# A change to a kernel

A Trainium2 kernel in raw Bass. Each change is traced through the code before it is run; then its result is given, and at the end why.

## The inputs

From the reference program:

~~~python
D_MODEL = 1024
BATCH = 1
SEQ = 256
DEPTH = 1
HEAD_DIM = 64
NSA_HEADS = 8
NSA_GROUPS = 2
NSA_HPG = NSA_HEADS // NSA_GROUPS
CMP_LEN = 32
CMP_STRIDE = 16
CMP_HIDDEN = 256
SEL_BLOCK = 64
SEL_TOPN = 16
WINDOW = 512
SB_HEADS = 8
Q_BLOCK = 128
ROPE_THETA = 10000.0
PEER_HEADS = 8
PEER_NKEYS = 128
PEER_N_EXPERTS = PEER_NKEYS * PEER_NKEYS
PEER_QDIM = 256
PEER_TOPK = 16
PEER_CHUNK = 128
EPS = 1e-6
NEG = -1e30
NSA_W = NSA_HEADS * HEAD_DIM
KV_W = NSA_GROUPS * HEAD_DIM
SB_W = SB_HEADS * HEAD_DIM
IN_WIDTH = NSA_W + 6 * KV_W + 3 * NSA_HEADS + 3 * SB_W + 2 * D_MODEL
kernel_name = "hybrid_nsa_stickbreaking_peer_block"
_drawn_inputs = setup_inputs
def setup_inputs(seed: int = 0) -> dict:
    key = jax.random.key(seed)
    ks = jax.random.split(key, 20)
    f = jnp.float32
    nrm = lambda k, shape, sc: jax.random.normal(k, shape, f) * sc
    L = DEPTH
    return {
        "x": nrm(ks[0], (BATCH, SEQ, D_MODEL), 1.0),
        "norm1_g": 1.0 + nrm(ks[1], (L, D_MODEL), 0.02),
        "w_in": nrm(ks[2], (L, D_MODEL, IN_WIDTH), D_MODEL ** -0.5),
        "q_norm_g": 1.0 + nrm(ks[3], (L, HEAD_DIM), 0.02),
        "k_norm_g": 1.0 + nrm(ks[4], (L, 3, HEAD_DIM), 0.02),
        "cmp_pos_k": nrm(ks[5], (L, CMP_LEN, HEAD_DIM), 0.1),
        "cmp_pos_v": nrm(ks[6], (L, CMP_LEN, HEAD_DIM), 0.1),
        "cmp_k_w1": nrm(ks[7], (L, CMP_LEN * HEAD_DIM, CMP_HIDDEN), (CMP_LEN * HEAD_DIM) ** -0.5),
        "cmp_k_w2": nrm(ks[8], (L, CMP_HIDDEN, HEAD_DIM), CMP_HIDDEN ** -0.5),
        "cmp_v_w1": nrm(ks[9], (L, CMP_LEN * HEAD_DIM, CMP_HIDDEN), (CMP_LEN * HEAD_DIM) ** -0.5),
        "cmp_v_w2": nrm(ks[10], (L, CMP_HIDDEN, HEAD_DIM), CMP_HIDDEN ** -0.5),
        "w_branch_nsa": nrm(ks[11], (L, NSA_W, D_MODEL), NSA_W ** -0.5),
        "w_branch_sb": nrm(ks[12], (L, SB_W, D_MODEL), SB_W ** -0.5),
        "w_out": nrm(ks[13], (L, D_MODEL, D_MODEL), D_MODEL ** -0.5),
        "norm2_g": 1.0 + nrm(ks[14], (L, D_MODEL), 0.02),
        "peer_w_query": nrm(ks[15], (L, D_MODEL, PEER_HEADS * PEER_QDIM), D_MODEL ** -0.5),
        "peer_subkeys": nrm(ks[16], (L, 2, PEER_NKEYS, PEER_QDIM // 2), (PEER_QDIM // 2) ** -0.5),
        "peer_u": nrm(ks[17], (L, PEER_N_EXPERTS, D_MODEL), D_MODEL ** -0.5),
        "peer_v": nrm(ks[18], (L, PEER_N_EXPERTS, D_MODEL), 0.5),
    }
def setup_inputs(seed=0):
    import zlib
    import numpy as np
    out = dict(_drawn_inputs(seed))
    spreads = {}
    factors = {'q_norm_g': 4.612, 'k_norm_g': 5.526, 'cmp_pos_k': 2.995}
    for name, (base, spread) in spreads.items():
        noise = np.random.default_rng([zlib.crc32(name.encode()), seed]).standard_normal(out[name].shape)
        drawn = base * np.exp(spread * noise) if base else spread * noise
        out[name] = __import__('jax').numpy.asarray(drawn.astype(out[name].dtype))
    for name, factor in factors.items():
        out[name] = (out[name] * factor).astype(out[name].dtype)
    return out
~~~

## The kernel

This version passes the check below. Parts that the changes do not touch are left out, as marked.

~~~python
from contextlib import ExitStack
import numpy as np
import concourse.bass as bass
from concourse import mybir
F32 = mybir.dt.float32
F32R = mybir.dt.float32r
U32 = mybir.dt.uint32
ALU = mybir.AluOpType
ACT = mybir.ActivationFunctionType
AXX = mybir.AxisListType.X
P = 128
D = 1024
T = 256
TB = T // P
KT = D // P
HD = 64
NH = 8
NG = 2
NC_ = (T - 32) // 16 + 1
CL = 32
CH = 256
TOPK = 16
NK = 128
NBLK = 128
EPS = 1e-6
NEG = -1e30
SCALE = 0.125
T_KC, T_VC = 0, 1
T_KV, T_Q = 2, 6
T_W1K, T_W1V = 10, 14
T_QSB, T_KSB = 18, 22
T_VSB = 26
T_GATE = 30
T_BR = 46
T_WQ = 62
N_PRE = 78
N_ALL = N_PRE + 2 * NBLK
RING = 4
SPLIT = 3
UNROLL = 12
ROUTER = 62
NGRP = T // 4
HALF = NBLK // 2
EARLY = 7
TILES_KEYS, TILES_PAIRS = 14, 25
TILES_NUMBERS = ROUTER - 2 - TILES_KEYS - TILES_PAIRS
PARAMS = dict(g1=8, g2=8, qg=64, kgc=64, kgs=128, posk=16, posv=16, w2k=128, w2v=128, subk=256, gw=192)
CONSTS = dict(cos=128, sin=128, cosc=64, sinc=64, tri=128, ones=128, mask=384 + 2 * NC_, msb=384, hasc=1)
KEPT = dict(ident=128, iota=128, iota16=16)
def offsets(table):
    out, at = {}, 0
# ... lines 52 to 55 left out
PAR, NPAR = offsets(PARAMS)
CST, NCST = offsets(CONSTS)
KEP, NKEP = offsets(KEPT)
def build(nc, x_d, wpre_d, u_d, v_d, par_d, cst_d, kep_d, out_d):
    with ExitStack() as ctx:
        def sb(name, shape, dt=F32):
            return ctx.enter_context(nc.sbuf_tensor(name, shape, dt))
        def sem(name):
            return ctx.enter_context(nc.semaphore(name))
        bank = [ctx.enter_context(nc.psum_tensor(f"bank{i}", [P, 512], F32)) for i in range(8)]
        u_bank = (bank[4], bank[5], bank[3])
        big = sb("big", [P, NBLK * T])
# ... lines 68 to 89 left out
        at = [0]
        def carve(n, start=None):
            if start is not None:
                at[0] = start
            a = at[0]
            at[0] += n
            assert at[0] <= NBLK * T
            return big[:, a:a + n]
# ... lines 98 to 100 left out
        def pv(k):
            a, n = PAR[k]
            return par[:, a:a + n]
        def cv_(k):
            a, n = CST[k]
            return cst[:, a:a + n]
        ident = kep[:, KEP["ident"][0]:KEP["ident"][0] + P]
        iota = kep[:, KEP["iota"][0]:KEP["iota"][0] + P]
        iota16 = kep[:, KEP["iota16"][0]:KEP["iota16"][0] + 16]
        xs = carve(TB * D).rearrange("p (b d) -> p b d", b=TB)
# ... lines 111 to 114 left out
        nrm_n, nrm_a, nrm_b, nrm_q, nrm_c = carve(512), carve(512), carve(512), carve(512), carve(128)
        qrot = carve(1024).rearrange("p (b c) -> p b c", b=2)
        krdup = carve(1024).rearrange("p (b s c) -> p b s c", b=2, s=4)
        kcd = carve(256)
        vsw = carve(512).rearrange("p (b c) -> p b c", b=2)
        vcs = carve(128)
        qT = carve(1024).rearrange("p (a t) -> p a t", a=4)
        kT = carve(1024).rearrange("p (a t) -> p a t", a=4)
        kcT = carve(32).rearrange("p (g c) -> p g c", g=2)
        qsbT = carve(1024).rearrange("p (a t) -> p a t", a=4)
        ksbT = carve(1024).rearrange("p (a t) -> p a t", a=4)
        vsb = carve(1024).rearrange("p (b c) -> p b c", b=2)
# ... lines 127 to 130 left out
        ggate = carve(48).rearrange("p (h c) -> p h c", c=6)
        sm = carve(2 * 828).rearrange("p (q c) -> p q c", q=2)
        att = carve(2 * 32).rearrange("p (q c) -> p q c", q=2)
        pT = carve(1024)
        sbt = carve(5 * 384).rearrange("p (k c) -> p k c", k=5)
        gates_at = at[0]
        gates = carve(4096).rearrange("p (a t) -> p a t", a=16)
        stok = big[:, gates_at:gates_at + 960]
        oT = carve(2048).rearrange("p (a t) -> p a t", a=8)
# ... lines 140 to 162 left out
        tile_used = sem("tile_used")
        dve_step = sem("dve_step")
        act_step = sem("act_step")
        N = {}
        def S(name):
            if name not in N:
                N[name] = sem(name)
            return N[name]
        def is_split(n):
            return not T_W1K <= n < T_W1V + 4
        def splits(n):
            return n - min(max(n - T_W1K, 0), 8)
# ... lines 175 to 179 left out
        def branch_tile(i):
            return T_BR + max(2 * i - 1, 0)
        def out_tile(i):
            return T_BR + min(2 * i + 2, 15)
        def mix_splits(i):
            first = branch_tile(i) + SPLIT
            return range(first, first + (1 if i == 0 else 3 if i == 7 else 2))
# ... lines 187 to 199 left out
        def _(sp):
            for b in range(TB):
                sp.dma_start(h[:, b, :], x_d[b * P:(b + 1) * P, :]).then_inc(x_in[b], 16)
            sp.dma_start(kep[:, :], kep_d).then_inc(kep_in, 16)
            sp.dma_start(par, par_d).then_inc(small_in, 16)
            sp.dma_start(cst, cst_d).then_inc(small_in, 16)
            def load(slot, src):
                sp.dma_start(raw[:, slot, :], src).then_inc(loaded[slot], 16)
            for n in range(RING):
                load(n, wpre_d[n])
            for n in range(RING, T_W1V + 4 + RING):
                if is_split(n - RING):
                    sp.wait_ge(lo_done, splits(n - RING + 1))
                else:
                    sp.wait_ge(tile_used, n - RING + 1)
                load(n % RING, wpre_d[n])
            def stream(src, first, at_, count):
                def one(i, j):
                    sp.wait_ge(lo_done, i * UNROLL + splits(first + at_ + j - RING + 1))
                    load((first + at_ + j) % RING,
                         src[bass.ds(i * UNROLL + (at_ + j), 1)].rearrange("a p c -> (a p) c"))
                each_tile(sp, count, one)
            begin = T_W1V + 4 + RING
            stream(wpre_d, 0, begin, T_WQ + 8 - begin)
            sp.wait_ge(S("h_sum"), 2 * TB)
            for b in range(TB):
                sp.dma_start(out_d[b * P:(b + 1) * P, :], h[:, b, :]).then_inc(S("h_saved"), 16)
            stream(wpre_d, 0, T_WQ + 8, N_PRE - T_WQ - 8)
            stream(u_d, N_PRE, 0, NBLK)
            stream(v_d, N_PRE + NBLK, 0, HALF)
            sp.wait_ge(S("h_saved"), 16 * TB)
            sp.wait_ge(tile_used, N_PRE + NBLK + T // 32)
            for b in range(TB):
                sp.dma_start(h[:, b, :], out_d[b * P:(b + 1) * P, :]).then_inc(S("h_back"), 16)
            stream(v_d, N_PRE + NBLK, HALF, HALF)
            for b in range(TB):
                for f in range(2):
                    c = slice(f * 512, (f + 1) * 512)
                    sp.wait_ge(S("out_ready"), 2 * b + f + 1)
                    sp.dma_start(out_d[b * P:(b + 1) * P, c], h[:, b, c]).then_inc(S("stored"), 16)
            sp.wait_ge(S("stored"), 32 * TB)
        @block.tensor
        def _(pe):
            def need(n):
                pe.wait_ge(hi_done, splits(n + 1))
                pe.wait_ge(lo_done, splits(n + 1))
            def tposed(n, out, x_ready=None):
                need(n)
                s = n % SPLIT
                for k in range(KT):
                    if x_ready is not None:
                        pe.wait_ge(S("xlo_ready"), x_ready + k + 1)
                    xh, xl = (xhi[:, k, :], xlo[:, k, :]) if n < T_WQ else (xqh[k], xql[k])
                    wh, wl = hi[:, s, k * P:(k + 1) * P], lo[:, s, k * P:(k + 1) * P]
                    pe.matmul(out, wh, xh, start=(k == 0), stop=False)
                    pe.matmul(out, wh, xl, start=False, stop=False)
                    m = pe.matmul(out, wl, xh, start=False, stop=(k == KT - 1))
                m.then_inc(tile_used, 1)
            def normal(n, i, outs):
                need(n)
                s = n % SPLIT
                for b in range(TB):
                    for kk in range(2):
                        k = 2 * i + kk
                        wh, wl = hi[:, s, kk * 512:kk * 512 + 512], lo[:, s, kk * 512:kk * 512 + 512]
                        xh, xl = xhi[:, k, b * P:(b + 1) * P], xlo[:, k, b * P:(b + 1) * P]
                        pe.matmul(outs[b], xh, wh, start=(k == 0), stop=False)
                        pe.matmul(outs[b], xh, wl, start=False, stop=False)
                        m = pe.matmul(outs[b], xl, wh, start=False, stop=(k == KT - 1))
                m.then_inc(tile_used, 1)
# ... lines 270 to 366 left out
            def scores(hh):
                r0, a, g = 64 * (hh % 2), hh // 2, hh // 4
                r = slice(r0, r0 + HD)
                if hh == 0:
                    pe.wait_ge(S("qkT_out"), 4)
                    pe.wait_ge(S("kcT_out"), 1)
                else:
                    pe.wait_ge(S("masked"), hh)
                for br, o in ((0, bank[4]), (1, bank[5])):
                    k = kT[r, 2 * br + g, :]
                    pe.matmul(o[:, 0:P], qT[r, a, 0:P], k[:, 0:P], start=True, stop=True)
                    m = pe.matmul(o[:, P:384], qT[r, a, P:T], k[:, 0:T], start=True, stop=True)
                for b in range(TB):
                    m = pe.matmul(bank[4][:, 384 + NC_ * b:384 + NC_ * (b + 1)], qT[r, a, b * P:(b + 1) * P],
                                  kcT[r, g, 0:NC_], start=True, stop=True)
                m.then_inc(S("scores"), 1)
            def sticks(hh):
                r0, a = 64 * (hh % 2), hh // 2
                r = slice(r0, r0 + HD)
                if hh == 0:
                    pe.wait_ge(S("qksb_out"), 4)
                    pe.wait_ge(S("vsb_out"), 1)
                else:
                    pe.wait_ge(S("x_ready"), hh)
                pe.matmul(bank[2][:, 0:T], ksbT[r, a, 0:P], qsbT[r, a, :], start=True, stop=True)
                m = pe.matmul(bank[2][:, T:384], ksbT[r, a, P:T], qsbT[r, a, P:T], start=True, stop=True)
                m.then_inc(S("z_ready"), 1)
            def gate_tile(g):
                if g >= 2:
                    pe.wait_ge(S("gate_exp"), g - 1)
                else:
                    pe.wait_ge(S("vsb_out"), 2)
                tposed(T_GATE + g, bank[g % 2][:, 0:T])
            pe.wait_ge(S("vc_out"), 1)
            pe.wait_ge(S("kcrot"), 1)
            for i in range(4):
                normal(T_VSB + i, i, [bank[2][:, :], bank[1][:, :]])
                if i == 0:
                    scores(0)
            sticks(0)
            for hh in range(NH):
                r0, a, g = 64 * (hh % 2), hh // 2, hh // 4
                gate_tile(2 * hh)
                pe.wait_ge(S("probs"), hh + 1)
                if hh == 0:
                    pe.wait_ge(S("qksb_out"), 4)
                else:
                    pe.wait_ge(S("pT_out"), 2 * hh)
                    pe.wait_ge(S("cmpT_out"), hh)
                    pe.wait_ge(S("osb_out"), hh)
                q = hh % 2
                for br in range(2):
                    for c in range(3):
                        m = pe.transpose(bank[6 + br][:, c * P:(c + 1) * P],
                                         sm[:, q, 414 * br + c * P:414 * br + (c + 1) * P], ident)
                m.then_inc(S("pT"), 1)
                for b in range(TB):
                    m = pe.transpose(bank[3][0:NC_, b * P:(b + 1) * P],
                                     sm[:, q, 384 + NC_ * b:384 + NC_ * (b + 1)], ident)
                m.then_inc(S("cmpT"), 1)
                if hh + 1 < NH:
                    scores(hh + 1)
                pe.wait_ge(S("l_masked"), hh + 1)
                L = sbt[:, 1, :]
                pe.matmul(bank[2][:, 0:T], cv_("tri"), L[:, 0:T], start=True, stop=False)
                pe.matmul(bank[2][:, P:T], cv_("ones"), L[:, T:384], start=False, stop=True)
                m = pe.matmul(bank[2][:, T:384], cv_("tri"), L[:, T:384], start=True, stop=True)
                m.then_inc(S("after"), 1)
                if hh + 1 < NH:
                    gate_tile(2 * hh + 1)
                    sticks(hh + 1)
                pe.wait_ge(S("pT_out"), 2 * hh + 2)
                pe.wait_ge(S("cmpT_out"), hh + 1)
                o = bank[3][r0:r0 + HD, 0:T]
                for br in range(2):
                    vcol = slice((2 * br + g) * HD, (2 * br + g + 1) * HD)
                    p0 = 384 * br
                    pe.matmul(o, vsw[:, 0, vcol], pT[:, p0:p0 + T], start=(br == 0), stop=False)
                    pe.matmul(o[:, P:T], vsw[:, 1, vcol], pT[:, p0 + T:p0 + 384], start=False, stop=False)
                m = pe.matmul(o, vcs[0:NC_, g * HD:(g + 1) * HD], pT[0:NC_, 768:1024], start=False, stop=True)
                m.then_inc(S("onsa"), 1)
                pe.wait_ge(S("a_ready"), hh + 1)
                o = bank[3][r0:r0 + HD, T:2 * T]
                vcol = slice(hh * HD, (hh + 1) * HD)
                pe.matmul(o, vsb[:, 0, vcol], sbt[:, 4, 0:T], start=True, stop=False)
                m = pe.matmul(o[:, P:T], vsb[:, 1, vcol], sbt[:, 4, T:384], start=False, stop=True)
                m.then_inc(S("osb"), 1)
            gate_tile(2 * NH - 1)
            def branch(i):
                n = branch_tile(i)
                if i == 0:
                    pe.wait_ge(S("masked"), NH)
                if i >= 2:
                    pe.wait_ge(S("mrg_read"), i - 1)
                need(n)
                s = n % SPLIT
                for br in range(2):
                    if i == 0:
                        pe.wait_ge(S("oT_split"), br + 1)
                    out = bank[4 + i % 2][:, br * T:(br + 1) * T]
                    for k in range(4):
                        c0 = (br * 4 + k) * P
                        wh, wl = hi[:, s, c0:c0 + P], lo[:, s, c0:c0 + P]
                        pe.matmul(out, wh, ohi[br][:, k, :], start=(k == 0), stop=False)
                        pe.matmul(out, wh, olo[br][:, k, :], start=False, stop=False)
                        m = pe.matmul(out, wl, ohi[br][:, k, :], start=False, stop=(k == 3))
                m.then_inc(tile_used, 1)
# ... lines 474 to 528 left out
            def loop_need(i, n):
                pe.wait_ge(hi_done, i * UNROLL + splits(n + 1))
                pe.wait_ge(lo_done, i * UNROLL + splits(n + 1))
# ... lines 532 to 564 left out
            def g_and_u(i, j):
                g_group(i, j, 0)
                u_tile(i, j, HALF)
# ... lines 568 to 603 left out
        def _(act):
            own = [0]
            def link(ins):
                own[0] += 1
                ins.then_inc(act_step, 1)
                act.wait_ge(act_step, own[0])
            def split_hi(n):
                act.wait_ge(loaded[n % RING], 16 * (n // RING + 1))
                if n >= SPLIT:
                    act.wait_ge(tile_used, slot_user(n) + 1)
                act.activation(hi[:, n % SPLIT, :], raw[:, n % RING, :], ACT.Copy).then_inc(hi_done, 1)
            def squares(b):
                act.activation(xs[:, b, :], h[:, b, :], ACT.Square, accum_out=st[:, b:b + 1]).then_inc(S("sq"), 1)
# ... lines 617 to 627 left out
            LN_EXP, GELU = "natural_log_exp_and_others", "gelu_apprx_tanh_and_others"
# ... lines 629 to 707 left out
            def softplus(hh):
                act.wait_ge(S("z_ready"), hh + 1)
                if hh:
                    act.wait_ge(S("z_read"), hh)
                sp_ = sbt[:, 2, :]
                link(act.activation(sp_, bank[2][:, 0:384], ACT.Abs))
                link(act.activation(sp_, sp_, ACT.Exp, scale=-1.0))
                act.activation(sp_, sp_, ACT.Ln, bias=1.0).then_inc(S("softplus"), 1)
            def gate_exp(g):
                act.wait_ge(tile_used, T_GATE + g + 1)
                act.activation(gates[:, g, :], bank[g % 2][:, 0:T], ACT.Exp,
                               scale=-1.0).then_inc(S("gate_exp"), 1)
            def exps(hh):
                q = hh % 2
                act.wait_ge(S("negmax"), hh + 1)
                for c, (c0, w_) in enumerate(((0, P), (P, T), (414, P), (414 + P, T), (384, NC_), (384 + NC_, NC_))):
                    x_ = sm[:, q, c0:c0 + w_]
                    m = act.activation(x_, x_, ACT.Exp, bias=att[:, q, 6 + c:7 + c], scale=SCALE,
                                       accum_out=att[:, q, 12 + c:13 + c])
                m.then_inc(S("exped"), 1)
            def osb_out(hh):
                r0, a = 64 * (hh % 2), hh // 2
                act.wait_ge(S("osb"), hh + 1)
                act.activation(oT.rearrange("p (k a) t -> p k a t", k=2)[r0:r0 + HD, :, a, :],
                               bank[3][r0:r0 + HD, :].rearrange("p (k t) -> p k t", k=2), ACT.Copy).then_inc(S("osb_out"), 1)
            exps(0)
            split_hi(31)
            split_hi(32)
            act.wait_ge(tile_used, T_VSB + 4)
            act.activation(vsb[:, 0, :], bank[2][:, :], ACT.Copy).then_inc(S("vsb_out"), 1)
            act.activation(vsb[:, 1, :], bank[1][:, :], ACT.Copy).then_inc(S("vsb_out"), 1)
            softplus(0)
            for hh in range(NH):
                split_hi(T_GATE + 2 * hh + 3)
                act.wait_ge(S("pT"), hh + 1)
                if hh:
                    act.wait_ge(S("onsa"), hh)
                for br in range(2):
                    act.activation(pT[:, 384 * br:384 * (br + 1)], bank[6 + br][:, 0:384],
                                   ACT.Copy).then_inc(S("pT_out"), 1)
                gate_exp(2 * hh)
                act.wait_ge(S("x_ready"), hh + 1)
                act.activation(sbt[:, 0, :], sbt[:, 0, :], ACT.Exp).then_inc(S("x_exp"), 1)
                if hh + 1 < NH:
                    exps(hh + 1)
                    osb_out(hh)
                    softplus(hh + 1)
                    split_hi(T_GATE + 2 * hh + 4)
                    gate_exp(2 * hh + 1)
            osb_out(NH - 1)
            act.wait_ge(S("osb_out"), NH)
            act.activation(ohi[0], oT[:, 0:4, :], ACT.Copy).then_inc(S("oT_hi"), 1)
            act.wait_ge(tile_used, T_GATE + 16)
            act.activation(ohi[1], oT[:, 4:8, :], ACT.Copy).then_inc(S("oT_hi"), 1)
            split_hi(T_GATE + 2 * NH + 2)
# ... lines 763 to 896 left out
        def _(dve):
            own = [0]
            def link(ins):
                own[0] += 1
                ins.then_inc(dve_step, 1)
                dve.wait_ge(dve_step, own[0])
            def split_lo(n):
                dve.wait_ge(hi_done, splits(n + 1))
                dve.tensor_tensor(lo[:, n % SPLIT, :], raw[:, n % RING, :], hi[:, n % SPLIT, :].bitcast(F32),
                                  ALU.subtract).then_inc(lo_done, 1)
# ... lines 907 to 982 left out
            def heads(ap_, nh):
                return ap_.rearrange("p (a d) -> p a d", a=nh)
            def per_slot(tab, p_, rep):
                return tab.unsqueeze(2).broadcast_to([p_, tab.shape[1], rep, HD])
# ... lines 987 to 1050 left out
            def mask_scores(hh):
                q = hh % 2
                dve.wait_ge(S("scores"), hh + 1)
                if hh >= 2:
                    dve.wait_ge(S("cmpT"), hh - 1)
                dve.tensor_tensor(sm[:, q, 0:414], bank[4][:, 0:414], cv_("mask"), ALU.add)
                dve.tensor_tensor(sm[:, q, 414:798], bank[5][:, 0:384], cv_("mask")[:, 0:384],
                                  ALU.add).then_inc(S("masked"), 1)
                dve.wait_ge(S("masked"), hh + 1)
                both = sm[:, q, :].rearrange("p (r c) -> p r c", c=414)
                mx = att[:, q, 0:4].rearrange("p (r b) -> p r b", b=2)
                dve.tensor_reduce(mx[:, :, 0:1], both[:, :, 0:P], AXX, ALU.max)
                dve.tensor_reduce(mx[:, :, 1:2], both[:, :, P:384], AXX, ALU.max)
                link(dve.tensor_reduce(att[:, q, 4:6], sm[:, q, 384:414].rearrange("p (b c) -> p b c", b=2), AXX, ALU.max))
                dve.tensor_scalar(att[:, q, 6:12], att[:, q, 0:6], -SCALE, None, ALU.mult).then_inc(S("negmax"), 1)
            def stick_logs(hh):
                dve.wait_ge(S("softplus"), hh + 1)
                if hh:
                    dve.wait_ge(S("a_ready"), hh)
                dve.scalar_tensor_tensor(sbt[:, 0, :], bank[2][:, 0:384], 0.0, sbt[:, 2, :], ALU.max, ALU.add)
                dve.scalar_tensor_tensor(sbt[:, 3, :], bank[2][:, 0:384], 0.0, sbt[:, 2, :], ALU.min,
                                         ALU.subtract).then_inc(S("z_read"), 1)
            def normalise(hh):
                q = hh % 2
                dve.wait_ge(S("exped"), hh + 1)
                link(dve.reciprocal(att[:, q, 18:24], att[:, q, 12:18]))
                link(dve.tensor_tensor(att[:, q, 18:24], att[:, q, 18:24], ggate[:, hh, :], ALU.mult))
                for c, (c0, w_) in enumerate(((0, P), (P, T), (414, P), (414 + P, T), (384, NC_), (384 + NC_, NC_))):
                    x_ = sm[:, q, c0:c0 + w_]
                    m = dve.tensor_scalar(x_, x_, att[:, q, 18 + c:19 + c], None, ALU.mult)
                m.then_inc(S("probs"), 1)
            mask_scores(0)
            split_lo(30)
            normalise(0)
            split_lo(31)
            split_lo(32)
            stick_logs(0)
            for hh in range(NH):
                split_lo(T_GATE + 2 * hh + 3)
                dve.wait_ge(S("cmpT"), hh + 1)
                if hh:
                    dve.wait_ge(S("onsa"), hh)
                dve.tensor_copy(pT[0:NC_, 768:1024], bank[3][0:NC_, 0:T]).then_inc(S("cmpT_out"), 1)
                if hh + 1 < NH:
                    mask_scores(hh + 1)
                dve.wait_ge(S("after"), hh + 1)
                dve.tensor_tensor(sbt[:, 0, :], sbt[:, 3, :], bank[2][:, 0:384], ALU.add).then_inc(S("x_ready"), 1)
                if hh + 1 < NH:
                    normalise(hh + 1)
                    stick_logs(hh + 1)
                    split_lo(T_GATE + 2 * hh + 4)
            for br in range(2):
                dve.wait_ge(S("oT_hi"), br + 1)
                dve.tensor_tensor(olo[br], oT[:, 4 * br:4 * br + 4, :], ohi[br].bitcast(F32),
                                  ALU.subtract).then_inc(S("oT_split"), 1)
# ... lines 1106 to 1305 left out
        def _(pool):
            for hh in range(NH):
                pool.wait_ge(S("z_read"), hh + 1)
                if hh:
                    pool.wait_ge(S("after"), hh)
                pool.tensor_tensor(sbt[:, 1, :], sbt[:, 0, :], cv_("msb"), ALU.mult).then_inc(S("l_masked"), 1)
                pool.wait_ge(S("x_exp"), hh + 1)
                if hh:
                    pool.wait_ge(S("osb"), hh)
                pool.tensor_tensor(sbt[:, 4, :], sbt[:, 0, :], cv_("msb"), ALU.mult).then_inc(S("a_ready"), 1)
            def xn_lo(k):
                pool.wait_ge(S("xn_hi"), k + 1)
                pool.tensor_tensor(xlo[:, k, :], xn[:, k % 2, :], xhi[:, k, :].bitcast(F32),
                                   ALU.subtract).then_inc(S("xn_lo"), 1)
# ... lines 1320 to 1382 left out
    at = 0
# ... lines 1384 to 1388 left out
    def stationary(w):
        return w.reshape(KT, P, -1, P).transpose(2, 1, 0, 3).reshape(-1, P, 1024)
    def moving(w):
        return w.reshape(4, 2, P, 512).transpose(0, 2, 1, 3).reshape(4, P, 1024)
    def compress(w):
        return w.reshape(4, 4, P, CH).transpose(0, 2, 1, 3).reshape(4, P, 1024)
    bn, bs, wo = a["w_branch_nsa"][0], a["w_branch_sb"][0], a["w_out"][0]
    both = np.concatenate([bn, bs], 0)
    br = stationary(both)
# ... lines 1398 to 1409 left out
    def put(name, x):
        at, n = PAR[name]
        par[:, at:at + n] = x
# ... lines 1413 to 1427 left out
    def put(name, x):
        at, n = CST[name]
        cst[:, at:at + n] = x
# ... lines 1431 to 1456 left out
def kernel(**inputs):
# ... lines 1458 to 1464 left out
    args = [nc.dram_tensor(k, x.shape, mybir.dt.from_np(x.dtype), kind="ExternalInput").ap() for k, x in arrays.items()]
    args.append(nc.dram_tensor("out_d", (T, D), F32, kind="ExternalOutput").ap())
# ... lines 1467 to 1470 left out
~~~

## The check

Each version is built for the chip and then run in the instruction-level simulator with its race detector on. The run must end, and the outputs must be finite and agree with the reference within bounds. A version can fail by a data race, a semaphore race, a deadlock, NaN or inf, wrong values, a read of memory that it has not written, or a refusal by the build. The simulator fills memory that was never written with NaN and refuses most reads of bytes that still belong to an earlier tile. The race detector takes semaphore waits and drains, with what follows from them, as order. Queue order serves between TensorE's matmuls and transposes, except in the row-tile case below; on another engine it does not order a compute instruction's write after an earlier compute instruction's read, whatever the distance. It also counts as data races, when nothing orders them, two engines on one PSUM bank and 32-partition quadrant, reads included; two matmuls from different row tiles of one tiling mode into one bank and quadrant; and two Pool instructions in which different Q7 cores both read or both write the same 16 partitions, the cores being counted from each operand's start partition. A wait on an engine's compute instruction covers its earlier compute instructions. Most reads of SBUF or PSUM bytes last written under another tensor's name are refused, padding included.

## Change 1, to the kernel above

~~~diff
--- before.py
+++ after.py
@@ -112,6 +112,7 @@
         gcq, gsq = (carve(128).rearrange("p (b d) -> p b d", b=2) for _ in range(2))
         gck, gsk = (carve(256).rearrange("p (b s d) -> p b s d", b=2, s=2) for _ in range(2))
         gcc, gsc = carve(64), carve(64)
+        nrm_at = at[0]
         nrm_n, nrm_a, nrm_b, nrm_q, nrm_c = carve(512), carve(512), carve(512), carve(512), carve(128)
         qrot = carve(1024).rearrange("p (b c) -> p b c", b=2)
         krdup = carve(1024).rearrange("p (b s c) -> p b s c", b=2, s=4)
@@ -129,10 +130,15 @@
         gsig = carve(48)
         gexpT = carve(T)[0:24, :]
         ggate = carve(48).rearrange("p (h c) -> p h c", c=6)
-        sm = carve(2 * 828).rearrange("p (q c) -> p q c", q=2)
-        att = carve(2 * 32).rearrange("p (q c) -> p q c", q=2)
-        pT = carve(1024)
-        sbt = carve(5 * 384).rearrange("p (k c) -> p k c", k=5)
+        sm = [z.rearrange("p (i c) -> p i c", i=2)
+              for z in (carve(2 * 828), xs.rearrange("p b d -> p (b d)")[:, 0:2 * 828])]
+        att = carve(4 * 32).rearrange("p (q i c) -> p q i c", q=2, i=2)
+        pT = (carve(1024), qrot.rearrange("p b c -> p (b c)"))
+        stick_x, stick_l = (carve(768).rearrange("p (i c) -> p i c", i=2) for _ in range(2))
+        stick_p, stick_m = (big[:, nrm_at + 768 * z:nrm_at + 768 * (z + 1)].rearrange("p (i c) -> p i c", i=2)
+                            for z in range(2))
+        stick_a = krdup.rearrange("p b s c -> p (b s c)")[:, 0:768].rearrange("p (i c) -> p i c", i=2)
+        z_bank = (bank[2], bank[1])
         gates_at = at[0]
         gates = carve(4096).rearrange("p (a t) -> p a t", a=16)
         stok = big[:, gates_at:gates_at + 960]
@@ -364,93 +370,115 @@
                 m = pe.transpose(bank[0][:, 16 * g:16 * g + NC_],
                                  kcd[0:NC_, g * P:(g + 1) * P], ident[0:NC_, 0:NC_])
             m.then_inc(S("kcT_ready"), 1)
-            def scores(hh):
-                r0, a, g = 64 * (hh % 2), hh // 2, hh // 4
-                r = slice(r0, r0 + HD)
-                if hh == 0:
+            rows = (slice(0, HD), slice(HD, P))
+            def scores(p, br):
+                g = p // 2
+                if p == 0 and br == 0:
                     pe.wait_ge(S("qkT_out"), 4)
                     pe.wait_ge(S("kcT_out"), 1)
                 else:
-                    pe.wait_ge(S("masked"), hh)
-                for br, o in ((0, bank[4]), (1, bank[5])):
-                    k = kT[r, 2 * br + g, :]
-                    pe.matmul(o[:, 0:P], qT[r, a, 0:P], k[:, 0:P], start=True, stop=True)
-                    m = pe.matmul(o[:, P:384], qT[r, a, P:T], k[:, 0:T], start=True, stop=True)
-                for b in range(TB):
-                    m = pe.matmul(bank[4][:, 384 + NC_ * b:384 + NC_ * (b + 1)], qT[r, a, b * P:(b + 1) * P],
-                                  kcT[r, g, 0:NC_], start=True, stop=True)
+                    pe.wait_ge(S("masked"), 2 * p + br)
+                for c0, q_, w_ in ((0, slice(0, P), P), (P, slice(P, T), T)):
+                    for i, r in enumerate(rows):
+                        m = pe.matmul(bank[4 + i][:, c0:c0 + w_], qT[r, p, q_], kT[r, 2 * br + g, 0:w_],
+                                      start=True, stop=True)
+                if br == 0:
+                    for b in range(TB):
+                        for i, r in enumerate(rows):
+                            m = pe.matmul(bank[4 + i][:, 384 + NC_ * b:384 + NC_ * (b + 1)], qT[r, p, b * P:(b + 1) * P],
+                                          kcT[r, g, 0:NC_], start=True, stop=True)
                 m.then_inc(S("scores"), 1)
-            def sticks(hh):
-                r0, a = 64 * (hh % 2), hh // 2
-                r = slice(r0, r0 + HD)
-                if hh == 0:
+            def sticks(p):
+                if p == 0:
                     pe.wait_ge(S("qksb_out"), 4)
-                    pe.wait_ge(S("vsb_out"), 1)
+                    pe.wait_ge(S("vsb_out"), 2)
                 else:
-                    pe.wait_ge(S("x_ready"), hh)
-                pe.matmul(bank[2][:, 0:T], ksbT[r, a, 0:P], qsbT[r, a, :], start=True, stop=True)
-                m = pe.matmul(bank[2][:, T:384], ksbT[r, a, P:T], qsbT[r, a, P:T], start=True, stop=True)
+                    pe.wait_ge(S("x_ready"), p)
+                for i, r in enumerate(rows):
+                    pe.matmul(z_bank[i][:, 0:T], ksbT[r, p, 0:P], qsbT[r, p, :], start=True, stop=True)
+                for i, r in enumerate(rows):
+                    m = pe.matmul(z_bank[i][:, T:384], ksbT[r, p, P:T], qsbT[r, p, P:T], start=True, stop=True)
                 m.then_inc(S("z_ready"), 1)
             def gate_tile(g):
-                if g >= 2:
-                    pe.wait_ge(S("gate_exp"), g - 1)
+                if g:
+                    pe.wait_ge(S("gate_exp"), g)
                 else:
-                    pe.wait_ge(S("vsb_out"), 2)
-                tposed(T_GATE + g, bank[g % 2][:, 0:T])
+                    pe.wait_ge(S("kcT_out"), 1)
+                tposed(T_GATE + g, bank[0][:, 0:T])
+            def probs_T(p, i):
+                pe.wait_ge(S("probs"), 2 * p + i + 1)
+                if p or i:
+                    pe.wait_ge(S("pT_out"), 2 * (2 * p + i))
+                if i == 0:
+                    if p == 0:
+                        pe.wait_ge(S("qksb_out"), 4)
+                    else:
+                        pe.wait_ge(S("osb_out"), p)
+                for br in range(2):
+                    for c in range(3):
+                        m = pe.transpose(bank[6 + br][:, c * P:(c + 1) * P],
+                                         sm[p % 2][:, i, 414 * br + c * P:414 * br + (c + 1) * P], ident)
+                m.then_inc(S("pT"), 1)
+                for b in range(TB):
+                    m = pe.transpose(bank[3][0:NC_, i * T + b * P:i * T + (b + 1) * P],
+                                     sm[p % 2][:, i, 384 + NC_ * b:384 + NC_ * (b + 1)], ident)
+                m.then_inc(S("cmpT"), 1)
+            def log_sums(p):
+                pe.wait_ge(S("l_masked"), p + 1)
+                for i in range(2):
+                    L = stick_l[:, i, :]
+                    pe.matmul(z_bank[i][:, 0:T], cv_("tri"), L[:, 0:T], start=True, stop=False)
+                    pe.matmul(z_bank[i][:, P:T], cv_("ones"), L[:, T:384], start=False, stop=True)
+                    m = pe.matmul(z_bank[i][:, T:384], cv_("tri"), L[:, T:384], start=True, stop=True)
+                m.then_inc(S("after"), 1)
+            def by_values(p):
+                g = p // 2
+                pe.wait_ge(S("pT_out"), 4 * p + 4)
+                pe.wait_ge(S("cmpT_out"), p + 1)
+                for br in range(2):
+                    vcol = slice((2 * br + g) * HD, (2 * br + g + 1) * HD)
+                    p0 = 384 * br
+                    for i, r in enumerate(rows):
+                        pe.matmul(bank[3][r, 0:T], vsw[:, 0, vcol], pT[i][:, p0:p0 + T], start=(br == 0), stop=False)
+                    for i, r in enumerate(rows):
+                        pe.matmul(bank[3][r, P:T], vsw[:, 1, vcol], pT[i][:, p0 + T:p0 + 384], start=False, stop=False)
+                for i, r in enumerate(rows):
+                    m = pe.matmul(bank[3][r, 0:T], vcs[0:NC_, g * HD:(g + 1) * HD], pT[i][0:NC_, 768:1024],
+                                  start=False, stop=True)
+                m.then_inc(S("onsa"), 1)
+                pe.wait_ge(S("a_ready"), p + 1)
+                for i, r in enumerate(rows):
+                    vcol = slice((2 * p + i) * HD, (2 * p + i + 1) * HD)
+                    pe.matmul(bank[3][r, T:2 * T], vsb[:, 0, vcol], stick_a[:, i, 0:T], start=True, stop=False)
+                for i, r in enumerate(rows):
+                    vcol = slice((2 * p + i) * HD, (2 * p + i + 1) * HD)
+                    m = pe.matmul(bank[3][r, T + P:2 * T], vsb[:, 1, vcol], stick_a[:, i, T:384], start=False, stop=True)
+                m.then_inc(S("osb"), 1)
             pe.wait_ge(S("vc_out"), 1)
             pe.wait_ge(S("kcrot"), 1)
             for i in range(4):
                 normal(T_VSB + i, i, [bank[2][:, :], bank[1][:, :]])
-                if i == 0:
-                    scores(0)
-            sticks(0)
-            for hh in range(NH):
-                r0, a, g = 64 * (hh % 2), hh // 2, hh // 4
-                gate_tile(2 * hh)
-                pe.wait_ge(S("probs"), hh + 1)
-                if hh == 0:
-                    pe.wait_ge(S("qksb_out"), 4)
-                else:
-                    pe.wait_ge(S("pT_out"), 2 * hh)
-                    pe.wait_ge(S("cmpT_out"), hh)
-                    pe.wait_ge(S("osb_out"), hh)
-                q = hh % 2
-                for br in range(2):
-                    for c in range(3):
-                        m = pe.transpose(bank[6 + br][:, c * P:(c + 1) * P],
-                                         sm[:, q, 414 * br + c * P:414 * br + (c + 1) * P], ident)
-                m.then_inc(S("pT"), 1)
-                for b in range(TB):
-                    m = pe.transpose(bank[3][0:NC_, b * P:(b + 1) * P],
-                                     sm[:, q, 384 + NC_ * b:384 + NC_ * (b + 1)], ident)
-                m.then_inc(S("cmpT"), 1)
-                if hh + 1 < NH:
-                    scores(hh + 1)
-                pe.wait_ge(S("l_masked"), hh + 1)
-                L = sbt[:, 1, :]
-                pe.matmul(bank[2][:, 0:T], cv_("tri"), L[:, 0:T], start=True, stop=False)
-                pe.matmul(bank[2][:, P:T], cv_("ones"), L[:, T:384], start=False, stop=True)
-                m = pe.matmul(bank[2][:, T:384], cv_("tri"), L[:, T:384], start=True, stop=True)
-                m.then_inc(S("after"), 1)
-                if hh + 1 < NH:
-                    gate_tile(2 * hh + 1)
-                    sticks(hh + 1)
-                pe.wait_ge(S("pT_out"), 2 * hh + 2)
-                pe.wait_ge(S("cmpT_out"), hh + 1)
-                o = bank[3][r0:r0 + HD, 0:T]
-                for br in range(2):
-                    vcol = slice((2 * br + g) * HD, (2 * br + g + 1) * HD)
-                    p0 = 384 * br
-                    pe.matmul(o, vsw[:, 0, vcol], pT[:, p0:p0 + T], start=(br == 0), stop=False)
-                    pe.matmul(o[:, P:T], vsw[:, 1, vcol], pT[:, p0 + T:p0 + 384], start=False, stop=False)
-                m = pe.matmul(o, vcs[0:NC_, g * HD:(g + 1) * HD], pT[0:NC_, 768:1024], start=False, stop=True)
-                m.then_inc(S("onsa"), 1)
-                pe.wait_ge(S("a_ready"), hh + 1)
-                o = bank[3][r0:r0 + HD, T:2 * T]
-                vcol = slice(hh * HD, (hh + 1) * HD)
-                pe.matmul(o, vsb[:, 0, vcol], sbt[:, 4, 0:T], start=True, stop=False)
-                m = pe.matmul(o[:, P:T], vsb[:, 1, vcol], sbt[:, 4, T:384], start=False, stop=True)
-                m.then_inc(S("osb"), 1)
+                if i < 2:
+                    scores(0, i)
+            for p in range(4):
+                gate_tile(4 * p)
+                if p == 0:
+                    sticks(0)
+                probs_T(p, 0)
+                gate_tile(4 * p + 1)
+                probs_T(p, 1)
+                if p < 3:
+                    scores(p + 1, 0)
+                if p:
+                    log_sums(p)
+                gate_tile(4 * p + 2)
+                if p == 0:
+                    log_sums(p)
+                if p < 3:
+                    scores(p + 1, 1)
+                    sticks(p + 1)
+                    gate_tile(4 * p + 3)
+                by_values(p)
             gate_tile(2 * NH - 1)
             def branch(i):
                 n = branch_tile(i)
@@ -705,57 +733,65 @@
                            ACT.Copy).then_inc(S("kcT_out"), 1)
             for n in range(29, 31):
                 split_hi(n)
-            def softplus(hh):
-                act.wait_ge(S("z_ready"), hh + 1)
-                if hh:
-                    act.wait_ge(S("z_read"), hh)
-                sp_ = sbt[:, 2, :]
-                link(act.activation(sp_, bank[2][:, 0:384], ACT.Abs))
-                link(act.activation(sp_, sp_, ACT.Exp, scale=-1.0))
-                act.activation(sp_, sp_, ACT.Ln, bias=1.0).then_inc(S("softplus"), 1)
+            def softplus(p):
+                act.wait_ge(S("z_ready"), p + 1)
+                if p:
+                    act.wait_ge(S("z_read"), p)
+                for i in range(2):
+                    link(act.activation(stick_p[:, i, :], z_bank[i][:, 0:384], ACT.Abs))
+                link(act.activation(stick_p, stick_p, ACT.Exp, scale=-1.0))
+                act.activation(stick_p, stick_p, ACT.Ln, bias=1.0).then_inc(S("softplus"), 1)
             def gate_exp(g):
                 act.wait_ge(tile_used, T_GATE + g + 1)
-                act.activation(gates[:, g, :], bank[g % 2][:, 0:T], ACT.Exp,
+                act.activation(gates[:, g, :], bank[0][:, 0:T], ACT.Exp,
                                scale=-1.0).then_inc(S("gate_exp"), 1)
-            def exps(hh):
-                q = hh % 2
-                act.wait_ge(S("negmax"), hh + 1)
+            def exps(p, i):
+                act.wait_ge(S("negmax"), p + 1)
                 for c, (c0, w_) in enumerate(((0, P), (P, T), (414, P), (414 + P, T), (384, NC_), (384 + NC_, NC_))):
-                    x_ = sm[:, q, c0:c0 + w_]
-                    m = act.activation(x_, x_, ACT.Exp, bias=att[:, q, 6 + c:7 + c], scale=SCALE,
-                                       accum_out=att[:, q, 12 + c:13 + c])
+                    x_ = sm[p % 2][:, i, c0:c0 + w_]
+                    m = act.activation(x_, x_, ACT.Exp, bias=att[:, p % 2, i, 6 + c:7 + c], scale=SCALE,
+                                       accum_out=att[:, p % 2, i, 12 + c:13 + c])
                 m.then_inc(S("exped"), 1)
-            def osb_out(hh):
-                r0, a = 64 * (hh % 2), hh // 2
-                act.wait_ge(S("osb"), hh + 1)
-                act.activation(oT.rearrange("p (k a) t -> p k a t", k=2)[r0:r0 + HD, :, a, :],
-                               bank[3][r0:r0 + HD, :].rearrange("p (k t) -> p k t", k=2), ACT.Copy).then_inc(S("osb_out"), 1)
-            exps(0)
+            def pT_out(p, i):
+                act.wait_ge(S("pT"), 2 * p + i + 1)
+                if p:
+                    act.wait_ge(S("onsa"), p)
+                for br in range(2):
+                    act.activation(pT[i][:, 384 * br:384 * (br + 1)], bank[6 + br][:, 0:384],
+                                   ACT.Copy).then_inc(S("pT_out"), 1)
+            def osb_out(p):
+                act.wait_ge(S("osb"), p + 1)
+                act.activation(oT.rearrange("p (k a) t -> p k a t", k=2)[:, :, p, :],
+                               bank[3][:, :].rearrange("p (k t) -> p k t", k=2), ACT.Copy).then_inc(S("osb_out"), 1)
+            exps(0, 0)
             split_hi(31)
-            split_hi(32)
+            exps(0, 1)
             act.wait_ge(tile_used, T_VSB + 4)
             act.activation(vsb[:, 0, :], bank[2][:, :], ACT.Copy).then_inc(S("vsb_out"), 1)
             act.activation(vsb[:, 1, :], bank[1][:, :], ACT.Copy).then_inc(S("vsb_out"), 1)
-            softplus(0)
-            for hh in range(NH):
-                split_hi(T_GATE + 2 * hh + 3)
-                act.wait_ge(S("pT"), hh + 1)
-                if hh:
-                    act.wait_ge(S("onsa"), hh)
-                for br in range(2):
-                    act.activation(pT[:, 384 * br:384 * (br + 1)], bank[6 + br][:, 0:384],
-                                   ACT.Copy).then_inc(S("pT_out"), 1)
-                gate_exp(2 * hh)
-                act.wait_ge(S("x_ready"), hh + 1)
-                act.activation(sbt[:, 0, :], sbt[:, 0, :], ACT.Exp).then_inc(S("x_exp"), 1)
-                if hh + 1 < NH:
-                    exps(hh + 1)
-                    osb_out(hh)
-                    softplus(hh + 1)
-                    split_hi(T_GATE + 2 * hh + 4)
-                    gate_exp(2 * hh + 1)
-            osb_out(NH - 1)
-            act.wait_ge(S("osb_out"), NH)
+            split_hi(32)
+            for p in range(4):
+                gate_exp(4 * p)
+                if p == 0:
+                    softplus(0)
+                pT_out(p, 0)
+                split_hi(T_GATE + 4 * p + 3)
+                gate_exp(4 * p + 1)
+                split_hi(T_GATE + 4 * p + 4)
+                pT_out(p, 1)
+                act.wait_ge(S("x_ready"), p + 1)
+                act.activation(stick_x, stick_x, ACT.Exp).then_inc(S("x_exp"), 1)
+                gate_exp(4 * p + 2)
+                split_hi(T_GATE + 4 * p + 5)
+                if p < 3:
+                    softplus(p + 1)
+                    gate_exp(4 * p + 3)
+                    exps(p + 1, 0)
+                    osb_out(p)
+                    exps(p + 1, 1)
+                    split_hi(T_GATE + 4 * p + 6)
+            osb_out(3)
+            act.wait_ge(S("osb_out"), NH // 2)
             act.activation(ohi[0], oT[:, 0:4, :], ACT.Copy).then_inc(S("oT_hi"), 1)
             act.wait_ge(tile_used, T_GATE + 16)
             act.activation(ohi[1], oT[:, 4:8, :], ACT.Copy).then_inc(S("oT_hi"), 1)
@@ -1048,57 +1084,76 @@
             dve.wait_ge(S("gates_n"), 1)
             for n in range(25, 30):
                 split_lo(n)
-            def mask_scores(hh):
-                q = hh % 2
-                dve.wait_ge(S("scores"), hh + 1)
-                if hh >= 2:
-                    dve.wait_ge(S("cmpT"), hh - 1)
-                dve.tensor_tensor(sm[:, q, 0:414], bank[4][:, 0:414], cv_("mask"), ALU.add)
-                dve.tensor_tensor(sm[:, q, 414:798], bank[5][:, 0:384], cv_("mask")[:, 0:384],
-                                  ALU.add).then_inc(S("masked"), 1)
-                dve.wait_ge(S("masked"), hh + 1)
-                both = sm[:, q, :].rearrange("p (r c) -> p r c", c=414)
-                mx = att[:, q, 0:4].rearrange("p (r b) -> p r b", b=2)
-                dve.tensor_reduce(mx[:, :, 0:1], both[:, :, 0:P], AXX, ALU.max)
-                dve.tensor_reduce(mx[:, :, 1:2], both[:, :, P:384], AXX, ALU.max)
-                link(dve.tensor_reduce(att[:, q, 4:6], sm[:, q, 384:414].rearrange("p (b c) -> p b c", b=2), AXX, ALU.max))
-                dve.tensor_scalar(att[:, q, 6:12], att[:, q, 0:6], -SCALE, None, ALU.mult).then_inc(S("negmax"), 1)
-            def stick_logs(hh):
-                dve.wait_ge(S("softplus"), hh + 1)
-                if hh:
-                    dve.wait_ge(S("a_ready"), hh)
-                dve.scalar_tensor_tensor(sbt[:, 0, :], bank[2][:, 0:384], 0.0, sbt[:, 2, :], ALU.max, ALU.add)
-                dve.scalar_tensor_tensor(sbt[:, 3, :], bank[2][:, 0:384], 0.0, sbt[:, 2, :], ALU.min,
-                                         ALU.subtract).then_inc(S("z_read"), 1)
-            def normalise(hh):
-                q = hh % 2
-                dve.wait_ge(S("exped"), hh + 1)
-                link(dve.reciprocal(att[:, q, 18:24], att[:, q, 12:18]))
-                link(dve.tensor_tensor(att[:, q, 18:24], att[:, q, 18:24], ggate[:, hh, :], ALU.mult))
+            def mask_scores(p, br):
+                q = p % 2
+                dve.wait_ge(S("scores"), 2 * p + br + 1)
+                if p >= 2 and br == 0:
+                    dve.wait_ge(S("cmpT"), 2 * (p - 1))
+                w_ = (414, 384)[br]
+                for i in range(2):
+                    m = dve.tensor_tensor(sm[q][:, i, 414 * br:414 * br + w_], bank[4 + i][:, 0:w_],
+                                          cv_("mask")[:, 0:w_], ALU.add)
+                m.then_inc(S("masked"), 1)
+            def maxima(p):
+                q = p % 2
+                dve.wait_ge(S("masked"), 2 * p + 2)
+                both = sm[q].rearrange("p i (r c) -> p i r c", c=414)
+                mx = att[:, q, :, 0:4].rearrange("p i (r b) -> p i r b", b=2)
+                dve.tensor_reduce(mx[:, :, :, 0:1], both[:, :, :, 0:P], AXX, ALU.max)
+                dve.tensor_reduce(mx[:, :, :, 1:2], both[:, :, :, P:384], AXX, ALU.max)
+                link(dve.tensor_reduce(att[:, q, :, 4:6], sm[q][:, :, 384:414].rearrange("p i (b c) -> p i b c", b=2),
+                                       AXX, ALU.max))
+                dve.tensor_scalar(att[:, q, :, 6:12], att[:, q, :, 0:6], -SCALE, None, ALU.mult).then_inc(S("negmax"), 1)
+            def stick_logs(p):
+                dve.wait_ge(S("softplus"), p + 1)
+                if p:
+                    dve.wait_ge(S("a_ready"), p)
+                for i in range(2):
+                    z_ = z_bank[i][:, 0:384]
+                    dve.scalar_tensor_tensor(stick_x[:, i, :], z_, 0.0, stick_p[:, i, :], ALU.max, ALU.add)
+                    m = dve.scalar_tensor_tensor(stick_m[:, i, :], z_, 0.0, stick_p[:, i, :], ALU.min, ALU.subtract)
+                m.then_inc(S("z_read"), 1)
+            def normalise(p, i):
+                a_ = att[:, p % 2, i, :]
+                dve.wait_ge(S("exped"), 2 * p + i + 1)
+                link(dve.reciprocal(a_[:, 18:24], a_[:, 12:18]))
+                link(dve.tensor_tensor(a_[:, 18:24], a_[:, 18:24], ggate[:, 2 * p + i, :], ALU.mult))
                 for c, (c0, w_) in enumerate(((0, P), (P, T), (414, P), (414 + P, T), (384, NC_), (384 + NC_, NC_))):
-                    x_ = sm[:, q, c0:c0 + w_]
-                    m = dve.tensor_scalar(x_, x_, att[:, q, 18 + c:19 + c], None, ALU.mult)
+                    x_ = sm[p % 2][:, i, c0:c0 + w_]
+                    m = dve.tensor_scalar(x_, x_, a_[:, 18 + c:19 + c], None, ALU.mult)
                 m.then_inc(S("probs"), 1)
-            mask_scores(0)
+            mask_scores(0, 0)
+            mask_scores(0, 1)
+            maxima(0)
             split_lo(30)
-            normalise(0)
+            normalise(0, 0)
             split_lo(31)
+            normalise(0, 1)
             split_lo(32)
             stick_logs(0)
-            for hh in range(NH):
-                split_lo(T_GATE + 2 * hh + 3)
-                dve.wait_ge(S("cmpT"), hh + 1)
-                if hh:
-                    dve.wait_ge(S("onsa"), hh)
-                dve.tensor_copy(pT[0:NC_, 768:1024], bank[3][0:NC_, 0:T]).then_inc(S("cmpT_out"), 1)
-                if hh + 1 < NH:
-                    mask_scores(hh + 1)
-                dve.wait_ge(S("after"), hh + 1)
-                dve.tensor_tensor(sbt[:, 0, :], sbt[:, 3, :], bank[2][:, 0:384], ALU.add).then_inc(S("x_ready"), 1)
-                if hh + 1 < NH:
-                    normalise(hh + 1)
-                    stick_logs(hh + 1)
-                    split_lo(T_GATE + 2 * hh + 4)
+            for p in range(4):
+                split_lo(T_GATE + 4 * p + 3)
+                split_lo(T_GATE + 4 * p + 4)
+                dve.wait_ge(S("cmpT"), 2 * p + 2)
+                if p:
+                    dve.wait_ge(S("onsa"), p)
+                for i in range(2):
+                    m = dve.tensor_copy(pT[i][0:NC_, 768:1024], bank[3][0:NC_, i * T:(i + 1) * T])
+                m.then_inc(S("cmpT_out"), 1)
+                if p < 3:
+                    mask_scores(p + 1, 0)
+                dve.wait_ge(S("after"), p + 1)
+                for i in range(2):
+                    m = dve.tensor_tensor(stick_x[:, i, :], stick_m[:, i, :], z_bank[i][:, 0:384], ALU.add)
+                m.then_inc(S("x_ready"), 1)
+                split_lo(T_GATE + 4 * p + 5)
+                if p < 3:
+                    mask_scores(p + 1, 1)
+                    maxima(p + 1)
+                    stick_logs(p + 1)
+                    normalise(p + 1, 0)
+                    normalise(p + 1, 1)
+                    split_lo(T_GATE + 4 * p + 6)
             for br in range(2):
                 dve.wait_ge(S("oT_hi"), br + 1)
                 dve.tensor_tensor(olo[br], oT[:, 4 * br:4 * br + 4, :], ohi[br].bitcast(F32),
@@ -1304,15 +1359,16 @@
                     dve.tensor_tensor(h[:, b, c], h[:, b, c], bank[2 * b + f][:, :], ALU.add).then_inc(S("out_ready"), 1)
         @block.gpsimd
         def _(pool):
-            for hh in range(NH):
-                pool.wait_ge(S("z_read"), hh + 1)
-                if hh:
-                    pool.wait_ge(S("after"), hh)
-                pool.tensor_tensor(sbt[:, 1, :], sbt[:, 0, :], cv_("msb"), ALU.mult).then_inc(S("l_masked"), 1)
-                pool.wait_ge(S("x_exp"), hh + 1)
-                if hh:
-                    pool.wait_ge(S("osb"), hh)
-                pool.tensor_tensor(sbt[:, 4, :], sbt[:, 0, :], cv_("msb"), ALU.mult).then_inc(S("a_ready"), 1)
+            msb = cv_("msb").unsqueeze(1).broadcast_to([P, 2, 384])
+            for p in range(4):
+                pool.wait_ge(S("z_read"), p + 1)
+                if p:
+                    pool.wait_ge(S("after"), p)
+                pool.tensor_tensor(stick_l, stick_x, msb, ALU.mult).then_inc(S("l_masked"), 1)
+                pool.wait_ge(S("x_exp"), p + 1)
+                if p:
+                    pool.wait_ge(S("osb"), p)
+                pool.tensor_tensor(stick_a, stick_x, msb, ALU.mult).then_inc(S("a_ready"), 1)
             def xn_lo(k):
                 pool.wait_ge(S("xn_hi"), k + 1)
                 pool.tensor_tensor(xlo[:, k, :], xn[:, k % 2, :], xhi[:, k, :].bitcast(F32),
~~~

### Trace

1. The hunks, in order.
 - Buffers: `nrm_at` marks the start of the norm scratch. `sm` becomes a pair of [P,2,828] buffers, the second over `xs`. `att` becomes 4*32. `pT[1]` lies over `qrot`, `stick_p`/`stick_m` over the norm scratch and `stick_a` over `krdup`. `stick_x`/`stick_l` are carved. `z_bank` is banks 2 and 1.
 - TensorE: heads go in pairs p=0..3. Scores use banks 4 and 5 (one per head), sticks banks 2 and 1, gates bank 0 only, cmp transposes both halves of bank 3, values bank 3.
 - ScalarE: softplus, gate_exp, exps, pT_out and osb_out per pair. `osb_out` now ends at 4.
 - VectorE: mask_scores(p, br), maxima, stick_logs, normalise(p, i).
 - Pool: two [P,2,384] multiplies per pair.

2. Space. The old carve was 1656+64+1024+1920 = 4664 columns; the new one is 1656+128+1024+1536 = 4344, so later regions move down. Overlays: 1656 of `xs`' 2048; 1536 from `nrm_at`, inside the 2176 of scratch; 768 of `krdup`' 1024; `qrot` exactly 1024. All fit.

3. Are the overlaid buffers free when first rewritten?
 - `pT[1]` is first written by `pT_out(0, 1)` after `pT` 2. TensorE reaches that after `qkT_out` 4, so the transposes out of `qrot` are past.
 - `stick_a` waits `z_read` 1, which follows softplus(0), `z_ready` 1 and that same TensorE order.
 - `stick_p` and `stick_m` follow `z_ready` 1, behind `pe.wait_ge(S("kcrot"), 1)`, the wait after the kc rotation.
 - `sm[1]` is first written after `scores` 3, behind the x transposes.
 - The norm code itself is left out (norm_x, rotate), so later use of the scratch cannot be checked. Nothing printed uses it.

4. Do the scores put two row tiles in one bank? `bank[4 + i]` takes head i with rows[i], so row tile 0 writes only bank 4 and row tile 64 only bank 5. The Trainium skill's PSUM page makes different row tiles in one bank and quadrant a collision; here the banks differ. Sticks use `z_bank[i]` in the same way. `by_values` has both heads in bank 3, but they are column tiles on partitions 0-63 and 64-127 with the same contraction rows; that page permits disjoint partitions. Closed.

5. Score hand-over. `scores(p, br)` waits `masked` 2p+br: (0,1) waits 1, (1,0) waits 2, (3,1) waits 7. The increment sits on the second head's add, so both banks have been read. The total is 8, and `branch(0)` waits `masked` NH = 8, which agrees. Columns 384:414 are written for br=0 only and read by its 414-wide add.

6. Reuse of `sm` and `att`. `mask_scores(2, 0)` waits `cmpT` 2, both transposes of pair 0; p=3 waits 4. `maxima` waits `masked` 2p+2 and reads r=0 at 0:384 and r=1 at 414:798, all written. Its `link` covers the two earlier reductions. The exps of pair p wait `negmax` p+1, and normalise waits `exped` 2p+i+1. `att` slots 18:24 are rewritten at p+2 after `cmpT` waits that follow `probs`. Ordered.

7. First values of the accumulators. In bank 3, `start=(br == 0)` clears bits on each head's own two quadrants, and later P:T matmuls add to bits set by the 0:T one. The stick matmul's `start=True` at T:2T clears bits of the finished 0:T part, but not its data, as the skill's PSUM page says. In `log_sums`, T:384 starts after 0:T is complete. No sum is lost.

8. Bank 3 traffic. `probs_T(p, 0)` waits `osb_out` p before overwriting. Head 0's transposes go to columns 0:256 and head 1's to 256:512. VectorE waits `cmpT` 2p+2 and copies both; `by_values` waits `cmpT_out` p+1, signalled by the second copy. ScalarE reads after `osb` p+1. No two engines overlap.

9. Banks 6 and 7: `probs_T(0, 1)` waits `pT_out` 2 and p=1, i=0 waits 4. `pT[i]` is rewritten after `onsa` p by both ScalarE and VectorE. `by_values(p)` needs `pT_out` 4p+4: 4, 8, 12, 16. Counts agree.

10. The stick chain. `softplus(p)` waits `z_read` p before rewriting `stick_p`. Is `stick_m`'s rewrite after VectorE's own earlier read ordered? It waits `softplus` p+1, from `z_ready` p+1, from `x_ready` p: yes. `stick_x` is rewritten after `a_ready` p; the x add follows `after` p+1, hence `l_masked`. Pool rewrites `stick_l` after `after` p and `stick_a` after `osb` p. TensorE writes `log_sums` after Pool's `l_masked`, itself after `z_read`, which both heads' reads precede. `sticks(p + 1)` waits `x_ready` p+1. The Pool operands keep one start partition. Closed.

11. Gates in bank 0. `gate_tile(g)` waits `gate_exp` g, so each read is over. Gate 0 waits `kcT_out` 1, the ScalarE read of bank 0. It now comes before the `qksb_out` wait; qksb_out's body is left out, but the printed kc transposes already write bank 0 earlier on TensorE. `vsb` banks 1 and 2 are guarded by `vsb_out` 2 in `sticks(0)`.

12. Deadlock, first pair. VectorE: masks, maxima, lo 30, normalise, lo 31, normalise, lo 32, stick_logs. ScalarE: exps, hi 31, exps, vsb, hi 32, gate_exp(0), softplus(0). TensorE: gate 0 (lo 30), sticks, probs_T, gate 1 (lo 31, gate_exp 1), probs_T, scores(1,0), gate 2 (lo 32, gate_exp 2), log_sums. hi 33 needs tile 30 and hi 34 tile 31, both used by then. VectorE takes lo 33, lo 34, copies, mask(1,0), then the x add. ScalarE then does gate_exp(2) and hi 35, matching lo 35. scores(1,1) waits `masked` 3, already given; sticks(1) waits `x_ready` 1; gate 3 needs lo 33. softplus(1), maxima, exps(1,0), osb_out(0), exps(1,1), hi 36 follow; VectorE's normalise and lo 36 follow them. It advances.

13. Middle and last. At p=1, gates 4, 5, 6 need lo 34, 35, 36, and log_sums(1) comes before gate 6; l_masked 2 needs only `z_read` 2 and `after` 1. At p=3, hi 45, 46, 47 need gates 12, 13, 14, issued before. Gate 15 needs `gate_exp` 15, supplied by `gate_exp(4 * p + 2)` = gate_exp(14). The split sequence ends at 47 and 48 follows, with none skipped.

14. Output layout and legality. Head 2p+i sits on rows[i] with a=p and g=p//2, as hh//2 and hh//4 gave. `osb_out` writes all 128 partitions of [:, k, p, :] from bank 3's halves, and the final wait is NH // 2 = 4. The reductions have three free dims. Pool touches only SBUF.

15. The consumer of gate 15, now in bank 0 instead of bank 1, and the later use of banks 0 and 1 are in left-out lines and stay open. The riskiest new access printed is the overlay of `stick_p` on the norm scratch, closed by `pe.wait_ge(S("kcrot"), 1)` ahead of `z_ready`. No fault was found, so the forecast is a pass.

Verdict before the run: it passes the check (chance of passing: 79 in 100).

### Result

The version passed the check. It also gave the right result on a Trainium2 chip.

## Why change 1 passed

A near version failed with a data race:

~~~text
PsumBankConflict: PSUM bank conflict (core 0): Activation READ(bank0) and the earlier PE WRITE(bank0) both use PSUM bank 0, partitions 0-31, and nothing orders them: the earlier instruction is PE instruction #557 and engine Activation is only synchronized with PE instructions through #528.
Prior Instruction I-1319 :  PE Matmult out=[dt.float32@bank0_set+256:[[512, 128], [1, 256]]] in=[dt.float32r@xhi_set+1536:[[2048, 128], [1, 256]], dt.float32r@lo_set+1792:[[3072, 128], [1, 128]]] start_tensor_calc=False stop_tensor_calc=False tile_size=(128, 128) tile_position=(0, 0) 
[cut]
~~~

From that version to this one (the hunks that bear on the fault; 3 others are left out):

~~~diff
--- before.py
+++ after.py
@@ -401,9 +401,9 @@
                 m.then_inc(S("z_ready"), 1)
             def gate_tile(g):
-                if g >= 2:
-                    pe.wait_ge(S("gate_exp"), g - 1)
+                if g:
+                    pe.wait_ge(S("gate_exp"), g)
                 else:
                     pe.wait_ge(S("kcT_out"), 1)
-                tposed(T_GATE + g, bank[0][:, (g % 2) * T:(g % 2 + 1) * T])
+                tposed(T_GATE + g, bank[0][:, 0:T])
             def probs_T(p, i):
                 pe.wait_ge(S("probs"), 2 * p + i + 1)
@@ -740,5 +744,5 @@
             def gate_exp(g):
                 act.wait_ge(tile_used, T_GATE + g + 1)
-                act.activation(gates[:, g, :], bank[0][:, (g % 2) * T:(g % 2 + 1) * T], ACT.Exp,
+                act.activation(gates[:, g, :], bank[0][:, 0:T], ACT.Exp,
                                scale=-1.0).then_inc(S("gate_exp"), 1)
             def exps(p, i):
~~~

The weakest place is bank 0. The earlier kernel alternated gate tiles between `bank[0]` and `bank[1]`, so a wait one tile behind was enough. With bank 1 now in `z_bank`, every gate tile is written by TensorE and read by ScalarE in bank 0. The line that keeps this right is `pe.wait_ge(S("gate_exp"), g)` under `if g:`: gate g starts only after ScalarE's read of gate g-1. ScalarE's own `act.wait_ge(tile_used, T_GATE + g + 1)` covers the other direction.

The near version split bank 0 into two halves and kept `g - 1` in the wait. Gate 1 then had no wait for the first read, although that read is in the same bank. The message shows this: the PE write is at `bank0_set+256`, the odd half, from `lo_set+1792`, which is slot 1, k=6, fitting tile 31, gate 1. The ScalarE read is likely `gate_exp(0)`; the message does not name its gate. The 29 instructions from #528 to #557 equal eight transposes of `probs_T(0, 0)` plus 21 matmuls of gate 1.

The deciding rule is in the message and the Trainium skill's PSUM page, which agree: two engines collide on bank and quadrant, whatever the columns. Disjoint halves therefore give no protection.

The trace in hindsight. The forecast was right. Step 11 decided it: one gate bank, with `gate_tile(g)` waiting `gate_exp` g so every earlier read is over. Steps 12 and 13 follow that stricter wait through the loop without a cycle. Step 15 named the norm-scratch overlay as riskiest rather than bank 0. Steps 3, 11 and 15 left norm code, `qksb_out` and later users of banks 0 and 1 open, and step 12 takes the earlier user of each slot without the unprinted `slot_user`; the pass settles these doubts for the simulator, and the chip gave the right result on its own run.

To carry over. When a change folds tiles that alternated between two PSUM banks into one, recheck the writer's wait: it must cover the other engine's last read of the whole bank and quadrant, even where the columns are disjoint.
